# A change to a kernel

A Trainium2 kernel in Tile. Each change is traced through the code before it is run; then its result is given, and at the end why.

## The inputs

From the reference program:

~~~python
D_MODEL = 1024
BATCH = 1
SEQ = 256
DEPTH = 2
N_HEADS = 16
HEAD_DIM = D_MODEL // N_HEADS
ROPE_DIM = HEAD_DIM // 4
ROPE_THETA = 500000.0
ATTN_SCALE = HEAD_DIM ** -0.5
DILATED_PAIRS = ((128, 1), (512, 4), (2048, 16))
N_DIL = len(DILATED_PAIRS)
BAND_BLOCK = 128
MOBA_BLOCK = 256
MOBA_TOPK = 3
MOBA_QCHUNK = 128
D_FF = 2816
CONV_WIDTH = 3
RMS_EPS = 1e-6
N_LAYERS_A = (DEPTH + 1) // 2
N_LAYERS_B = DEPTH // 2
kernel_name = "hybrid_dilated_moba_convffn"
_drawn_inputs = setup_inputs
def setup_inputs(seed: int = 0) -> dict:
    key = jax.random.key(seed)
    ks = jax.random.split(key, 16)
    hd_all = N_HEADS * HEAD_DIM
    def w(k, shape, fan_in):
        return jax.random.normal(k, shape, jnp.float32) * fan_in ** -0.5
    def gain(k, shape):
        return 1.0 + 0.1 * jax.random.normal(k, shape, jnp.float32)
    return {
        'x': jax.random.normal(ks[0], (BATCH, SEQ, D_MODEL), jnp.float32),
        'attn_norm': gain(ks[1], (DEPTH, D_MODEL)),
        'a_w_qkv': w(ks[2], (N_LAYERS_A, D_MODEL, 3 * N_DIL * hd_all), D_MODEL),
        'a_q_norm': gain(ks[3], (N_LAYERS_A, N_DIL, HEAD_DIM)),
        'a_k_norm': gain(ks[4], (N_LAYERS_A, N_DIL, HEAD_DIM)),
        'a_w_o': w(ks[5], (N_LAYERS_A, hd_all, D_MODEL), hd_all),
        'b_w_qkv': w(ks[6], (N_LAYERS_B, D_MODEL, 3 * hd_all), D_MODEL),
        'b_q_norm': gain(ks[7], (N_LAYERS_B, HEAD_DIM)),
        'b_k_norm': gain(ks[8], (N_LAYERS_B, HEAD_DIM)),
        'b_w_o': w(ks[9], (N_LAYERS_B, hd_all, D_MODEL), hd_all),
        'ffn_norm': gain(ks[10], (DEPTH, D_MODEL)),
        'ffn_w_up': w(ks[11], (DEPTH, D_MODEL, 2 * D_FF), D_MODEL),
        'ffn_conv_w': w(ks[12], (DEPTH, CONV_WIDTH, 2 * D_FF), CONV_WIDTH),
        'ffn_conv_b': 0.01 * jax.random.normal(ks[13], (DEPTH, 2 * D_FF), jnp.float32),
        'ffn_w_down': w(ks[14], (DEPTH, D_FF, D_MODEL), D_FF),
    }
def setup_inputs(seed=0):
    import zlib
    import numpy as np
    out = dict(_drawn_inputs(seed))
    spreads = {}
    factors = {'a_q_norm': 2.836,
     'a_k_norm': 2.823,
     'b_q_norm': 3.488,
     'b_k_norm': 3.897,
     'ffn_conv_b': 5.261}
    for name, (base, spread) in spreads.items():
        noise = np.random.default_rng([zlib.crc32(name.encode()), seed]).standard_normal(out[name].shape)
        drawn = base * np.exp(spread * noise) if base else spread * noise
        out[name] = __import__('jax').numpy.asarray(drawn.astype(out[name].dtype))
    for name, factor in factors.items():
        out[name] = (out[name] * factor).astype(out[name].dtype)
    return out
~~~

## The kernel

This version passes the check below.

~~~python
import math
from contextlib import ExitStack
import numpy as np
import concourse.bass as bass
import concourse.tile as tile
from concourse import mybir
from concourse.masks import make_identity
from concourse._compat import with_exitstack
F32 = mybir.dt.float32
F32R = mybir.dt.float32r
I32 = mybir.dt.int32
AF = mybir.ActivationFunctionType
ALU = mybir.AluOpType
AX = mybir.AxisListType
P = 128
D = 1024
S = 256
NH = 16
HD = 64
NG = 3
DFF = 2816
NFB = DFF // P
PK = 8 + 64 + 128 + 2 * 8 * NFB
EPS = 1e-6
HS = 4
SW = HS * HD
NSEC = NH // HS
NEG = -1.0e30
LATE = 2
QB = 8
PAIRS = ((128, 1), (512, 4), (2048, 16))
def r32(ap):
    return ap.bitcast(F32)
@with_exitstack
def trunk_kernel(ctx, tc, x, attn_norm, a_w_qkv, a_w_o, b_w_qkv, b_w_o, ffn_norm, ffn_w_up, ffn_w_down,
                 pack, mask_a, mask_b, out):
    nc = tc.nc
    cp = ctx.enter_context(tc.tile_pool(name="cp", bufs=1))
    wp = ctx.enter_context(tc.tile_pool(name="wp", bufs=1))
    bp = ctx.enter_context(tc.tile_pool(name="bp", bufs=1))
    sp = ctx.enter_context(tc.tile_pool(name="sp", bufs=1))
    ps = ctx.enter_context(tc.tile_pool(name="ps", bufs=1, space=bass.MemoryType.PSUM))
    xr = cp.tile([P, 2, D], F32, name="xr")
    def gain_row(eng, src, l):
        g = cp.tile([P, D], F32, name="gain", bufs=1)
        eng.dma_start(g, src[l:l + 1, :].to_broadcast([P, D]))
        return g
    nc.sync.dma_start(xr[:, 0, :], x[0, 0:P, :])
    gain = gain_row(nc.sync, attn_norm, 0)
    nc.sync.dma_start(xr[:, 1, :], x[0, P:S, :])
    ident = cp.tile([P, P], F32, name="ident")
    make_identity(nc, ident)
    def load_unit(src):
        shape = list(src.shape)
        raw = wp.tile(shape, F32, name="raw", bufs=3)
        if len(shape) > 3 and shape[2] > 1:
            for i in range(shape[1]):
                nc.sync.dma_start(raw[:, i], src[:, i])
        else:
            nc.sync.dma_start(raw, src)
        hi = wp.tile(shape, F32R, name="whi", bufs=8)
        lo = wp.tile(shape, F32R, name="wlo", bufs=8)
        nc.scalar.activation(hi, raw, AF.Copy)
        nc.vector.tensor_sub(lo, raw, r32(hi))
        return hi, lo
    def rsqrt(ssq, n, scale, shape):
        v = sp.tile(shape, F32, name="rs_v", bufs=2)
        nc.vector.tensor_scalar(v, ssq, scale, EPS, op0=ALU.mult, op1=ALU.add)
        yi = sp.tile(shape, I32, name="rs_y", bufs=3)
        nc.vector.tensor_scalar(yi, v.bitcast(I32), -0.5, 1597463007.0, op0=ALU.mult, op1=ALU.add)
        y = yi.bitcast(F32)
        for _ in range(3):
            t = sp.tile(shape, F32, name="rs_t", bufs=3)
            nc.vector.scalar_tensor_tensor(t, y, -0.5, y, op0=ALU.mult, op1=ALU.mult)
            nc.vector.tensor_mul(t, t, v)
            y2 = sp.tile(shape, F32, name="rs_y2", bufs=3)
            nc.vector.scalar_tensor_tensor(y2, t, 1.5, y, op0=ALU.add, op1=ALU.mult)
            y = y2
        return y
    def split_T(dst, k0, c, src_ps):
        cs = slice(c * P, (c + 1) * P)
        s = src_ps.rearrange("p (k t) -> p k t", t=P)
        nc.scalar.activation(dst[:, k0:k0 + 4, 0, cs], s, AF.Copy)
        nc.vector.tensor_sub(dst[:, k0:k0 + 4, 1, cs], s, r32(dst[:, k0:k0 + 4, 0, cs]))
    def norm_T(dst, c, gain):
        acc = sp.tile([P, 2], F32, name="nacc", bufs=2)
        for h in range(2):
            junk = sp.tile([P, 512], F32, name="sq", bufs=2)
            nc.scalar.activation(junk, xr[:, c, h * 512:(h + 1) * 512], AF.Square,
                                 accum_out=acc[:, h:h + 1])
        ssq = sp.tile([P, 1], F32, name="nssq", bufs=2)
        nc.vector.tensor_add(ssq, acc[:, 0:1], acc[:, 1:2])
        r = rsqrt(ssq, 1, 1.0 / D, [P, 1])
        for h in range(2):
            xn = bp.tile([P, 512], F32, name="qk", bufs=4)
            nc.vector.scalar_tensor_tensor(xn, xr[:, c, h * 512:(h + 1) * 512], r,
                                           gain[:, h * 512:(h + 1) * 512], op0=ALU.mult, op1=ALU.mult)
            t = ps.tile([P, 512], F32, name="acc", bufs=3)
            for k in range(4):
                nc.tensor.transpose(t[:, k * P:(k + 1) * P], xn[:, k * P:(k + 1) * P], ident)
            split_T(dst, h * 4, c, t)
    def new_T():
        return cp.tile([P, 8, 2, S], F32R, name="xT", bufs=2)
    xT = new_T()
    norm_T(xT, 0, gain)
    norm_T(xT, 1, gain)
    pk = cp.tile([P, PK], F32, name="pk")
    nc.gpsimd.dma_start(pk, pack)
    mA = cp.tile([P, 1152], F32, name="mA")
    nc.gpsimd.dma_start(mA, mask_a)
    mB = cp.tile([P, 384], F32, name="mB")
    nc.gpsimd.dma_start(mB, mask_b)
    gcol = pk[:, 0:8].rearrange("p (j g) -> p j g", j=2)
    tab = pk[:, 8:72].rearrange("p (c j d) -> p c j d", c=2, j=2)
    gbf = pk[:, 72:200].rearrange("p (m d) -> p m d", d=16)
    cwT = [pk[:, 200 + l * 176:376 + l * 176] for l in range(2)]
    CG = cp.tile([P, 2, 4, 2, 16], F32, name="CG")
    SG = cp.tile([P, 2, 4, 2, 16], F32, name="SG")
    for c in range(2):
        o = CG[:, c].rearrange("p g j d -> p (g j) d")
        nc.gpsimd.tensor_mul(o, tab[:, c, 0:1, :].to_broadcast([P, 8, 16]), gbf)
        o = SG[:, c].rearrange("p g j d -> p (g j) d")
        nc.gpsimd.tensor_mul(o[:, :, 0:8], tab[:, c, 1:2, 0:8].to_broadcast([P, 8, 8]), gbf[:, :, 8:16])
        nc.gpsimd.tensor_mul(o[:, :, 8:16], tab[:, c, 1:2, 8:16].to_broadcast([P, 8, 8]), gbf[:, :, 0:8])
    gqk = cp.tile([P, 4], F32, name="gqk")
    nc.gpsimd.tensor_mul(gqk, gcol[:, 0, :], gcol[:, 1, :])
    nc.gpsimd.memset(gqk[0:16, :], 1.0)
    nc.gpsimd.memset(gqk[64:80, :], 1.0)
    def mm3(acc, T, k, c, hi, lo, first, last):
        cs = slice(c * P, (c + 1) * P)
        nc.tensor.matmul(acc, T[:, k, 0, cs], hi, start=first, stop=False)
        nc.tensor.matmul(acc, T[:, k, 1, cs], hi, start=False, stop=False)
        nc.tensor.matmul(acc, T[:, k, 0, cs], lo, start=False, stop=last)
    def block(T, cols, width):
        acc = [ps.tile([P, 512], F32, name="acc", bufs=3) for _ in range(2)]
        nk = 1024 // width
        for u in range(8 // nk):
            hi, lo = load_unit(cols(u * nk, nk))
            for c in range(2):
                for kk in range(nk):
                    k = u * nk + kk
                    mm3(acc[c][:, 0:width], T, k, c, hi[:, kk], lo[:, kk], k == 0, k == 7)
        return acc
    def attention(xT, w_qkv, ng, g0, mask):
        H3 = ng * NH * HD
        wv = w_qkv.rearrange("(k p) n -> p k n", p=P)
        moff = [0, ng * P]
        aT = new_T()
        def cols(k0, nk, c0, n, stride):
            return bass.AP(tensor=wv.tensor, offset=wv.offset + k0 * P * 3 * H3 + c0,
                           ap=[[3 * H3, P], [P * 3 * H3, nk], [stride, n], [1, SW]])
        def product(c0, n, stride, acc):
            nk = 1024 // (n * SW)
            acc.extend(ps.tile([P, 512], F32, name="acc", bufs=3) for _ in range(2))
            for u in range(8 // nk):
                hi, lo = load_unit(cols(u * nk, nk, c0, n, stride))
                for c in range(2):
                    for kk in range(nk):
                        k = u * nk + kk
                        mm3(acc[c][:, 0:n * SW], xT, k, c, hi[:, kk].rearrange("p j n -> p (j n)"),
                            lo[:, kk].rearrange("p j n -> p (j n)"), k == 0, k == 7)
                if u < 8 // nk - 1:
                    yield
        def qk_block(sec, g, outs):
            acc = []
            yield from product(g * NH * HD + sec * SW, 2, H3, acc)
            ssq = sp.tile([P, 2, 8], F32, name="qssq", bufs=2)
            qk = []
            for c in range(2):
                t = bp.tile([P, 512], F32, name="qk", bufs=4)
                nc.scalar.activation(t, acc[c], AF.Copy)
                sq = sp.tile([P, 512], F32, name="sq", bufs=2)
                nc.scalar.activation(sq, acc[c], AF.Square)
                nc.vector.tensor_reduce(ssq[:, c, :], sq.rearrange("p (h d) -> p h d", d=HD), axis=AX.X,
                                        op=ALU.add)
                qk.append(t)
            late.append(lambda: qk_post(g, qk, ssq, outs))
            yield
        def qk_post(g, qk, ssq, outs):
            rs = rsqrt(ssq, 16, 1.0 / HD, [P, 2, 8])
            for c in range(2):
                t = qk[c]
                t3 = t.rearrange("p (h d) -> p h d", d=HD)
                nc.vector.tensor_mul(t3, t3, rs[:, c, :, None].to_broadcast([P, 8, HD]))
                t4 = t.rearrange("p (j h d) -> p j h d", j=2, d=HD)
                ra = sp.tile([P, 2, HS, 16], F32, name="ra", bufs=2)
                rb = sp.tile([P, 2, HS, 16], F32, name="rb", bufs=2)
                cg = CG[:, c, g0 + g]
                sg = SG[:, c, g0 + g]
                nc.vector.tensor_mul(ra, t4[:, :, :, 0:16], cg[:, :, None, :].to_broadcast([P, 2, HS, 16]))
                for lo_, hi_ in ((0, 8), (8, 0)):
                    nc.vector.tensor_mul(rb[:, :, :, lo_:lo_ + 8], t4[:, :, :, hi_:hi_ + 8],
                                         sg[:, :, None, lo_:lo_ + 8].to_broadcast([P, 2, HS, 8]))
                nc.vector.tensor_add(t4[:, :, :, 0:16], ra, rb)
            for pr in range(HS // 2):
                tp = ps.tile([P, 512], F32, name="acc", bufs=3)
                for j in range(2):
                    for c in range(2):
                        o = j * S + c * P
                        i = j * SW + pr * P
                        nc.tensor.transpose(tp[:, o:o + P], qk[c][:, i:i + P], ident)
                t0 = bp.tile([P, 2, P], F32, name="qkT0", bufs=QB)
                q1 = bp.tile([P, 2, P], F32R, name="qT1", bufs=QB)
                kT = bp.tile([P, 2, S], F32R, name="kT", bufs=QB)
                gk = gqk[:, g0 + g:g0 + g + 1]
                nc.scalar.activation(q1[:, 0], tp[:, P:S], AF.Copy)
                nc.scalar.activation(kT[:, 0], tp[:, S:2 * S], AF.Copy, scale=gk)
                nc.vector.tensor_sub(q1[:, 1], tp[:, P:S], r32(q1[:, 0]))
                nc.vector.scalar_tensor_tensor(kT[:, 1], tp[:, S:2 * S], gk, r32(kT[:, 0]),
                                               op0=ALU.mult, op1=ALU.subtract)
                nc.scalar.activation(t0[:, 0], tp[:, 0:P], AF.Copy)
                nc.scalar.activation(t0[:, 1], tp[:, S:S + P], AF.Copy, scale=gk)
                outs.append((t0, q1, kT))
        def v_block(sec, g, n, outs):
            acc = []
            yield from product(2 * H3 + g * NH * HD + sec * SW, n, NH * HD, acc)
            res = []
            for c in range(2):
                t = bp.tile([P, n * SW], F32, name=f"v{n}", bufs=3)
                nc.scalar.activation(t, acc[c][:, 0:n * SW], AF.Copy)
                res.append(t)
            for i in range(n):
                outs.append([res[c][:, i * SW:(i + 1) * SW] for c in range(2)])
            yield
        steps = []
        for c in range(2):
            m = min(HS, 1024 // (ng * (c + 1) * P))
            steps += [(c, tuple(range(h, h + m))) for h in range(0, HS, m)]
        O, den = {}, {}
        def step(sec, c, heads, qkT, v):
            nb = c + 1
            w = nb * P
            n = ng * w
            tot = n * len(heads)
            nblk = ng * nb
            if heads[0] == 0:
                den[c] = sp.tile([P, HS], F32, name="den", bufs=2)
            Sp = ps.tile([P, 1024], F32, name="S", bufs=1)
            off = {h: (h % 2) * 512 + i // 2 * n if len(heads) > 1 else 0 for i, h in enumerate(heads)}
            for i in range(0, len(heads), 2):
                for g in range(ng):
                    for a, b in ((0, 0), (1, 0), (0, 1))[0:1 if c == 0 else 3]:
                        for h in heads[i:i + 2]:
                            pr, e = divmod(h, 2)
                            rows = slice(e * HD, (e + 1) * HD)
                            t0, q1, kT = qkT[g][pr]
                            o = Sp[:, off[h] + g * w:off[h] + (g + 1) * w]
                            if c == 0:
                                nc.tensor.matmul(o, t0[rows, 0], t0[rows, 1], start=True, stop=True)
                            else:
                                nc.tensor.matmul(o, q1[rows, a], kT[rows, b], start=(a + b == 0), stop=(b == 1))
            sm = bp.tile([P, 1024], F32, name="sm", bufs=2)
            mx = sp.tile([P, len(heads)], F32, name="mx", bufs=3)
            nb_ = sp.tile([P, len(heads)], F32, name="nbias", bufs=3)
            for i, h in enumerate(heads):
                sl = slice(i * n, (i + 1) * n)
                nc.vector.tensor_tensor_reduce(
                    out=sm[:, sl], in0=Sp[:, off[h]:off[h] + n], in1=mask[:, moff[c]:moff[c] + n], op0=ALU.add,
                    op1=ALU.max, scale=1.0, scalar=-3.0e38, accum_out=mx[:, i:i + 1])
                nc.vector.tensor_scalar_mul(nb_[:, i:i + 1], mx[:, i:i + 1], -(HD ** -0.5))
                nc.scalar.activation(sm[:, sl], sm[:, sl], AF.Exp, bias=nb_[:, i:i + 1], scale=HD ** -0.5,
                                     accum_out=den[c][:, h:h + 1])
            yield
            Tp = ps.tile([P, 1024], F32, name="PT", bufs=1)
            for b in range(nblk * len(heads)):
                nc.tensor.transpose(Tp[:, b * P:(b + 1) * P], sm[:, b * P:(b + 1) * P], ident)
            pT = bp.tile([P, 1024], F32, name="pT", bufs=2)
            nc.scalar.activation(pT[:, 0:tot], Tp[:, 0:tot], AF.Copy)
            yield
            if heads[0] == 0:
                O[c] = ps.tile([P, 512], F32, name="O", bufs=1)
            for i, h in enumerate(heads):
                for b in range(nblk):
                    g, kc = divmod(b, nb)
                    bb = i * nblk + b
                    nc.tensor.matmul(O[c][:, h * HD:(h + 1) * HD], pT[:, bb * P:(bb + 1) * P],
                                     v[g][kc][:, h * HD:(h + 1) * HD], start=(b == 0), stop=(b == nblk - 1))
            if heads[-1] == HS - 1:
                rd = sp.tile([P, HS], F32, name="rd", bufs=2)
                nc.vector.reciprocal(rd, den[c])
                at = bp.tile([P, SW], F32, name="at", bufs=1)
                nc.vector.tensor_mul(at.rearrange("p (h d) -> p h d", d=HD),
                                     O[c][:, 0:SW].rearrange("p (h d) -> p h d", d=HD),
                                     rd[:, :, None].to_broadcast([P, HS, HD]))
                tp = ps.tile([P, 512], F32, name="acc", bufs=3)
                for k in range(2):
                    nc.tensor.transpose(tp[:, k * P:(k + 1) * P], at[:, k * P:(k + 1) * P], ident)
                cs = slice(c * P, (c + 1) * P)
                k0 = sec * 2
                s = tp[:, 0:2 * P].rearrange("p (k t) -> p k t", t=P)
                nc.scalar.activation(aT[:, k0:k0 + 2, 0, cs], s, AF.Copy)
                nc.vector.tensor_sub(aT[:, k0:k0 + 2, 1, cs], s, r32(aT[:, k0:k0 + 2, 0, cs]))
        live, pending = [], []
        def tick():
            if pending:
                live.append(step(*pending.pop(0)))
            for s in list(live):
                if next(s, 0) == 0:
                    live.remove(s)
        def drain():
            while pending or live:
                tick()
                yield
        nq, nv = 4 * ng, 2 * ng
        every = (nq + nv) // len(steps)
        pos = 0
        late, due = [], []
        for sec in range(NSEC):
            qk = [[] for _ in range(ng)]
            v = []
            gens = [qk_block(sec, g, qk[g]) for g in range(ng)]
            gens += [v_block(sec, 0, 2, v), v_block(sec, 2, 1, v)] if ng == 3 else [v_block(sec, 0, 1, v)]
            cnt = 0
            for gen in gens:
                for _ in gen:
                    cnt += 1
                    pos += 1
                    while late:
                        due.append((pos + LATE, late.pop()))
                    while due and due[0][0] <= pos:
                        due.pop(0)[1]()
                    if cnt == nq + LATE:
                        pending += [(sec, c, heads, qk, v) for c, heads in steps]
                    if (pos - nq - LATE) % every == 0 and (pending or live):
                        tick()
        return aT, drain()
    def out_proj(aT, rest, w_o, gain, dst):
        wv = w_o.rearrange("(k p) n -> p k n", p=P)
        units = {}
        acc = {}
        def piece(c, n, u0, u1):
            if u0 == 0:
                acc[n] = ps.tile([P, 512], F32, name="acc", bufs=3)
            for u in range(u0, u1):
                if (n, u) not in units:
                    units[n, u] = load_unit(wv[:, 2 * u:2 * u + 2, n * 512:(n + 1) * 512])
                hi, lo = units[n, u]
                for kk in range(2):
                    k = 2 * u + kk
                    mm3(acc[n], aT, k, c, hi[:, kk], lo[:, kk], k == 0, k == 7)
            if u1 == 4:
                sl = xr[:, c, n * 512:(n + 1) * 512]
                nc.vector.tensor_add(sl, acc[n], sl)
        for c in range(2):
            piece(c, 0, 0, 3)
            next(rest, 0)
            piece(c, 1, 0, 3)
            next(rest, 0)
            if c == 1:
                for _ in rest:
                    pass
            piece(c, 0, 3, 4)
            piece(c, 1, 3, 4)
            norm_T(dst, c, gain)
            next(rest, 0)
    def ffn(xT, l, finish):
        wu = ffn_w_up[l].rearrange("(k p) n -> p k n", p=P)
        wd = ffn_w_down[l].rearrange("(b p) n -> p b n", p=P)
        cw = cwT[l]
        dacc = [ps.tile([P, 1024], F32, name=n, bufs=1) for n in ("S", "PT")]
        NTAIL = 2
        NSPLIT = 0
        def up(fb):
            u2 = ps.tile([P, 512], F32, name="acc", bufs=3)
            ws = [load_unit(wu[:, :, j * DFF + fb * P:j * DFF + (fb + 1) * P]) for j in range(2)]
            parts = ((slice(0, P),), (slice(P, S),)) if fb < NSPLIT else ((slice(0, S),),)
            for part in parts:
                for j in range(2):
                    hi, lo = ws[j]
                    for ts in part:
                        o = u2[:, j * S + ts.start:j * S + ts.stop]
                        for k in range(8):
                            nc.tensor.matmul(o, hi[:, k], xT[:, k, 0, ts], start=(k == 0), stop=False)
                            nc.tensor.matmul(o, hi[:, k], xT[:, k, 1, ts], start=False, stop=False)
                            nc.tensor.matmul(o, lo[:, k], xT[:, k, 0, ts], start=False, stop=(k == 7))
            t2 = bp.tile([P, 2, S], F32, name="qk", bufs=4)
            for j in range(2):
                b = j * NFB + fb
                u = u2[:, j * S:(j + 1) * S]
                t = t2[:, j]
                nc.scalar.activation(t, u, AF.Identity, bias=cw[:, 132 + b:133 + b], scale=cw[:, 88 + b:89 + b])
                nc.vector.scalar_tensor_tensor(t[:, 1:S], u[:, 0:S - 1], cw[:, 44 + b:45 + b], t[:, 1:S],
                                               op0=ALU.mult, op1=ALU.add)
                nc.vector.scalar_tensor_tensor(t[:, 2:S], u[:, 0:S - 2], cw[:, b:b + 1], t[:, 2:S],
                                               op0=ALU.mult, op1=ALU.add)
            a2 = sp.tile([P, 2, S], F32, name="sq", bufs=2)
            nc.scalar.activation(a2[:, 0], t2[:, 0], AF.Silu)
            nc.vector.tensor_mul(a2[:, 1], a2[:, 0], t2[:, 1])
            ah = bp.tile([P, 2, S], F32R, name="kT", bufs=QB)
            nc.scalar.activation(ah[:, 0], a2[:, 1], AF.Copy)
            nc.vector.tensor_sub(ah[:, 1], a2[:, 1], r32(ah[:, 0]))
            return ah, load_unit(wd[:, fb, :])
        def down(fb, ah, w, c):
            cs = slice(c * P, (c + 1) * P)
            hi, lo = w
            for n in range(2):
                o = dacc[c][:, n * 512:(n + 1) * 512]
                ns = slice(n * 512, (n + 1) * 512)
                nc.tensor.matmul(o, ah[:, 0, cs], hi[:, ns], start=(fb == 0), stop=False)
                nc.tensor.matmul(o, ah[:, 1, cs], hi[:, ns], start=False, stop=False)
                nc.tensor.matmul(o, ah[:, 0, cs], lo[:, ns], start=False, stop=(fb == NFB - 1))
        LAG = 1
        res = {}
        for fb in range(NFB + LAG):
            if fb < NFB:
                res[fb] = up(fb)
            d = fb - LAG
            if 0 <= d < NFB - NTAIL:
                for c in range(2):
                    down(d, *res.pop(d), c) if c == 1 else down(d, *res[d], c)
        for c in range(2):
            for d in range(NFB - NTAIL, NFB):
                down(d, *res[d], c)
            finish(c, dacc[c])
    aT, rest = attention(xT, a_w_qkv[0], NG, 0, mA)
    gain = gain_row(nc.gpsimd, ffn_norm, 0)
    xT = new_T()
    out_proj(aT, rest, a_w_o[0], gain, xT)
    gain = gain_row(nc.gpsimd, attn_norm, 1)
    xT2 = new_T()
    def fin0(c, acc):
        for n in range(2):
            sl = xr[:, c, n * 512:(n + 1) * 512]
            nc.vector.tensor_add(sl, acc[:, n * 512:(n + 1) * 512], sl)
        norm_T(xT2, c, gain)
    ffn(xT, 0, fin0)
    aT, rest = attention(xT2, b_w_qkv[0], 1, 3, mB)
    gain = gain_row(nc.gpsimd, ffn_norm, 1)
    xT = new_T()
    out_proj(aT, rest, b_w_o[0], gain, xT)
    def fin1(c, acc):
        for n in range(2):
            sl = xr[:, c, n * 512:(n + 1) * 512]
            nc.vector.tensor_add(sl, acc[:, n * 512:(n + 1) * 512], sl)
            nc.sync.dma_start(out[0, c * P:(c + 1) * P, n * 512:(n + 1) * 512], sl)
    ffn(xT, 1, fin1)
_INS = ["x", "attn_norm", "a_w_qkv", "a_w_o", "b_w_qkv", "b_w_o", "ffn_norm", "ffn_w_up", "ffn_w_down"]
def _rope():
    f = np.float32
    inv = f(500000.0) ** (-np.arange(0, 16, 2, dtype=f) / f(16))
    ang = np.arange(S, dtype=f)[:, None] * inv.astype(f)[None, :]
    cos, sin = np.cos(ang).astype(f), np.sin(ang).astype(f)
    return np.stack([np.concatenate([cos, cos], 1), np.concatenate([-sin, sin], 1)], 1)
def _pack(a_q_norm, a_k_norm, b_q_norm, b_k_norm, ffn_conv_w, ffn_conv_b):
    g = np.stack([np.concatenate([a_q_norm[0], b_q_norm]), np.concatenate([a_k_norm[0], b_k_norm])])
    col = np.tile(g.transpose(2, 0, 1).reshape(HD, 8), (2, 1))
    tab = _rope().reshape(2, P, 32).transpose(1, 0, 2).reshape(P, 64)
    rows = np.broadcast_to(g[:, :, 0:16].transpose(1, 0, 2).reshape(1, 128), (P, 128))
    taps = np.concatenate([ffn_conv_w, ffn_conv_b[:, None]], 1).reshape(2, 4 * 2 * NFB, P)
    return np.concatenate([col, tab, rows, taps[0].T, taps[1].T], 1)
def _constants():
    f = np.float32
    t = np.arange(S)[:, None]
    s = np.arange(S)[None, :]
    d = t - s
    ms = [(d >= 0) & (d % dil == 0) & (d <= w) for w, dil in PAIRS]
    add = [np.where(m, f(0), f(NEG)).astype(f) for m in ms]
    mask_a = np.concatenate([m[:P, :P] for m in add] + [m[P:, :] for m in add], 1)
    caus = np.where(d >= 0, f(0), f(NEG)).astype(f)
    mask_b = np.concatenate([caus[:P, :P], caus[P:, :]], 1)
    return {"mask_a": mask_a, "mask_b": mask_b}
def kernel(**inputs):
    import concourse.bacc as _bacc
    from concourse.bass_utils import run_bass_kernel_spmd as _run
    nc = _bacc.Bacc("TRN2", target_bir_lowering=False, num_devices=1)
    arrays, args = {}, []
    inputs = {k: np.asarray(v) for k, v in inputs.items()}
    small = ("a_q_norm", "a_k_norm", "b_q_norm", "b_k_norm", "ffn_conv_w", "ffn_conv_b")
    more = {"pack": _pack(*(inputs[k] for k in small)), **_constants()}
    for name in _INS + list(more):
        a = np.ascontiguousarray(more[name] if name in more else inputs[name])
        arrays[f"in_{name}_dram"] = a
        args.append(nc.dram_tensor(f"in_{name}_dram", a.shape, mybir.dt.from_np(a.dtype), kind="ExternalInput").ap())
    args.append(nc.dram_tensor("out_0_dram", (1, S, D), F32, kind="ExternalOutput").ap())
    with tile.TileContext(nc) as tc:
        trunk_kernel(tc, *args)
    r = _run(nc, [arrays], core_ids=[0])
    return r.results[0]["out_0_dram"]
~~~

## The check

Each version is built for the chip and then run in the instruction-level simulator with its race detector on. The run must end, and the outputs must be finite and agree with the reference within bounds. A version can fail by a data race, a semaphore race, a deadlock, NaN or inf, wrong values, a read of memory that it has not written, or a refusal by the build. The simulator fills memory that was never written with NaN and refuses most reads of bytes that still belong to an earlier tile. Tile gives a tile its slot at its first write; tiles of one tag take their slots in the order in which the code first writes them, while other ready work may be reordered; a deadlock over slots is found when the kernel is built.

## Change 1, to the kernel above

~~~diff
--- before.py
+++ after.py
@@ -63,18 +63,20 @@
         nc.scalar.activation(hi, raw, AF.Copy)
         nc.vector.tensor_sub(lo, raw, r32(hi))
         return hi, lo
-    def rsqrt(ssq, n, scale, shape):
+    def rsqrt(ssq, scale, shape):
+        e = nc.gpsimd
         v = sp.tile(shape, F32, name="rs_v", bufs=2)
-        nc.vector.tensor_scalar(v, ssq, scale, EPS, op0=ALU.mult, op1=ALU.add)
+        e.tensor_scalar(v, ssq, scale, EPS, op0=ALU.mult, op1=ALU.add)
         yi = sp.tile(shape, I32, name="rs_y", bufs=3)
-        nc.vector.tensor_scalar(yi, v.bitcast(I32), -0.5, 1597463007.0, op0=ALU.mult, op1=ALU.add)
+        e.tensor_scalar(yi, v.bitcast(I32), -0.5, 1597463007.0, op0=ALU.mult, op1=ALU.add)
         y = yi.bitcast(F32)
         for _ in range(3):
             t = sp.tile(shape, F32, name="rs_t", bufs=3)
-            nc.vector.scalar_tensor_tensor(t, y, -0.5, y, op0=ALU.mult, op1=ALU.mult)
-            nc.vector.tensor_mul(t, t, v)
+            e.tensor_mul(t, y, y)
+            e.tensor_mul(t, t, v)
+            e.tensor_scalar(t, t, -0.5, 1.5, op0=ALU.mult, op1=ALU.add)
             y2 = sp.tile(shape, F32, name="rs_y2", bufs=3)
-            nc.vector.scalar_tensor_tensor(y2, t, 1.5, y, op0=ALU.add, op1=ALU.mult)
+            e.tensor_mul(y2, t, y)
             y = y2
         return y
     def split_T(dst, k0, c, src_ps):
@@ -90,7 +92,7 @@
                                  accum_out=acc[:, h:h + 1])
         ssq = sp.tile([P, 1], F32, name="nssq", bufs=2)
         nc.vector.tensor_add(ssq, acc[:, 0:1], acc[:, 1:2])
-        r = rsqrt(ssq, 1, 1.0 / D, [P, 1])
+        r = rsqrt(ssq, 1.0 / D, [P, 1])
         for h in range(2):
             xn = bp.tile([P, 512], F32, name="qk", bufs=4)
             nc.vector.scalar_tensor_tensor(xn, xr[:, c, h * 512:(h + 1) * 512], r,
@@ -177,7 +179,7 @@
             late.append(lambda: qk_post(g, qk, ssq, outs))
             yield
         def qk_post(g, qk, ssq, outs):
-            rs = rsqrt(ssq, 16, 1.0 / HD, [P, 2, 8])
+            rs = rsqrt(ssq, 1.0 / HD, [P, 2, 8])
             for c in range(2):
                 t = qk[c]
                 t3 = t.rearrange("p (h d) -> p h d", d=HD)
@@ -358,7 +360,7 @@
         wd = ffn_w_down[l].rearrange("(b p) n -> p b n", p=P)
         cw = cwT[l]
         dacc = [ps.tile([P, 1024], F32, name=n, bufs=1) for n in ("S", "PT")]
-        NTAIL = 2
+        NTAIL = 4
         NSPLIT = 0
         def up(fb):
             u2 = ps.tile([P, 512], F32, name="acc", bufs=3)
~~~

### Trace

1. The diff, hunk by hunk.
 - `rsqrt` loses the parameter `n` and gets `e = nc.gpsimd`. All its ops move to that engine, on tags rs_v (2), rs_y (3), rs_t (3) and rs_y2 (3). Each `scalar_tensor_tensor` pair is respelled as `tensor_mul`, `tensor_mul`, `tensor_scalar`, `tensor_mul`.
 - The call in `norm_T` drops the 1; shape [P, 1].
 - The call in `qk_post` drops the 16; shape [P, 2, 8].
 - `NTAIL` goes from 2 to 4. This touches the lifetimes of `ah` (tag kT, 8) and of the down weights (whi and wlo, 8 each), plus the order of writes to `dacc` (S and PT).

2. Call signatures. The two printed calls are `rsqrt(ssq, 1.0 / D, [P, 1])` and `rsqrt(ssq, 1.0 / HD, [P, 2, 8])`. Both match `(ssq, scale, shape)`. `n` was not used in the body, and no third call exists.

3. Arithmetic. The old iteration was t = -0.5·y·y, t = t·v, y2 = (t + 1.5)·y. The new one is t = y·y, t = t·v, t = -0.5·t + 1.5, y2 = t·y. Algebraically they agree, with rounding differences of a few ulp. Can y·y overflow? The mean square v is of order 1, so y is near 1. Even at v = EPS, y is about 1000 and y·y about 1e6. It stays finite.

4. The seed. `yi` reads `v.bitcast(I32)` and writes int32 as bits·(-0.5) + 1597463007. For v near 1 the bits are 1065353216, giving about 1064786399, inside int32. In fp32 that rounds to a multiple of 64, which perturbs the mantissa by about 1e-5. The Trainium skill's GPSIMD reference says the ordinary elementwise path there computes in fp32, with exact integers only for an all-32-bit-integer TENSOR_TENSOR add. A different rounding of the conversion would shift the seed by a few bits. Three Newton steps take a 3.4% seed error to about 2e-3, then about 5e-6, then below fp32 precision, so the seed detail vanishes.

5. Does any new Pool operand sit in PSUM? `ssq` in `norm_T` is tile nssq from `sp`. `ssq` in `qk_post` is tile qssq from `sp`, written by `tensor_reduce` from `sq`, also `sp`. v, yi, t and y2 are all `sp`. No PSUM operand reaches Pool. The tensors are fp32 or int32, at most 16 elements, with immediate scalars. The kernel already issues `nc.gpsimd.tensor_mul`; `tensor_scalar` with two immediates is new on that engine, and its builder is not printed.

6. Ordering on Pool. `e.tensor_mul(t, t, v)` writes exactly the elements it reads, on the same partitions, so each core reads its own 16 partitions. The skill's warning concerns a Pool instruction reading partitions that another core wrote, and every operand here starts at partition 0 and spans 128. Tile also records the read-after-write and emits waits. Consumers on VectorE (`r` as scalar, `rs` as broadcast) read the tile y2 across engines, which is a tracked dependency.

7. Slots in `rsqrt`. One call first-writes one rs_v, one rs_y, three rs_t and three rs_y2. The first y2 reads t and yi; the second reads the first y2. At most two y2 are live within a call, plus the result held by an earlier call: three slots. Two `norm_T` calls back to back: the first call's final y2 frees after its two `xn` ops, which depend only on xr, gain and r. Progress never needs the second call. The tile counts match those before the change.

8. Could the Pool queue block itself? The queue also carries `gain_row(nc.gpsimd, ...)` into tag gain, bufs=1. That DMA waits for readers of the old gain, the `xn` ops, which now wait on Pool's rsqrt. For the second gain row, the rsqrt ops of `out_proj`'s two `norm_T` calls precede the DMA in the code. The `xn` ops must be scheduled before the slot is released, and the rsqrt ops before them, so the DMA cannot be queued ahead of what it waits for. `pk`, `mA` and `mB` are issued after the first two `norm_T` calls, and those need none of them. No cycle.

9. NTAIL by hand, NFB = 22, LAG = 1. fb=0: up(0), d=-1, nothing. fb=1: up(1), then down 0 for c=0 and c=1 with a pop. fb=10: up(10), down 9. fb=18: up(18), down 17, the last in the loop since d < 18. fb=19, 20, 21: up only. fb=22: d=21, skipped. The tail runs d=18..21 for c=0, finish(0), then d=18..21 for c=1, finish(1). Every d is done once per c; start falls at fb==0 and stop at 21, in order. `res[18..21]` are never popped, so no KeyError.

10. Are eight whi slots enough? Each up makes three tiles: two up units, then one down unit. After wd18 come u19a, u19b, wd19, u20a, u20b, wd20, u21a, u21b, wd21. Held at up(21): wd18, wd19, wd20 plus u21a and u21b = 5, then wd21 = 6, against 8. Slots come from a free pool, so this fits. wlo counts the same.

11. What if slots rotated strictly instead? Then u21b, eighth after wd18, would want wd18's slot, whose last reader is down(18, c=1). down(18, 1) needs only ah18, wd18 and down(17, 1) on the PT accumulator; it does not need up(21) or finish(0). That ready work could be scheduled first. Only strict rotation with frozen engine order would lock. The base kernel speaks against that pair: `qk_post` first-writes two acc tiles while a product already holds two of three, so rotation would hand the second a slot that the product's later matmuls still need.

12. Other held tags. kT: ah18..21 are 4 of 8. raw frees after its split. u2 (acc, 3) and t2 (qk, 4) are finished within up. fin0's `norm_T` takes acc and qk after up(21). The next attention loads with four whi held and four free, and its matmuls wait on xT2, which depends on the tail and not on those loads.

13. PSUM banks. Both `dacc` tiles keep two banks each. down for c=1 writes PT while fin0 reads S, as separate tiles. No new bank sharing appears, and no tile grew, so space is unchanged.

14. Weighing. No certain fault emerges. The riskiest new access is the unpopped wd18 across `load_unit` in up(19)..up(21), closed by `hi = wp.tile(shape, F32R, name="whi", bufs=8)` against six live. Next is Pool's int32 `tensor_scalar`, closed by the three Newton steps. The forecast is a pass, with remaining doubt on slot policy and on Pool's acceptance of the new op.

Verdict before the run: it passes the check (chance of passing: 87 in 100).

### Result

The version passed the check.

## Why change 1 passed

A near version was refused by the build:

~~~text
ValueError: I-93: Engine Pool is invalid for TensorScalarPtr instruction. Must be DVE. A scalar_tensor_tensor runs only on the Vector engine (DVE), and the compiler refuses the program. Use nc.vector.scalar_tensor_tensor
  line 477, in kernel: trunk_kernel(tc, *args)
  line 106, in trunk_kernel: norm_T(xT, 0, gain)
  line 94, in norm_T: r = rsqrt(ssq, 1.0 / D, [P, 1])
  line 75, in rsqrt: e.scalar_tensor_tensor(t, y, -0.5, y, op0=ALU.mult, op1=ALU.mult)
~~~

From that version to this one:

~~~diff
--- before.py
+++ after.py
@@ -73,8 +73,9 @@
         for _ in range(3):
             t = sp.tile(shape, F32, name="rs_t", bufs=3)
-            e.scalar_tensor_tensor(t, y, -0.5, y, op0=ALU.mult, op1=ALU.mult)
+            e.tensor_mul(t, y, y)
             e.tensor_mul(t, t, v)
+            e.tensor_scalar(t, t, -0.5, 1.5, op0=ALU.mult, op1=ALU.add)
             y2 = sp.tile(shape, F32, name="rs_y2", bufs=3)
-            e.scalar_tensor_tensor(y2, t, 1.5, y, op0=ALU.add, op1=ALU.mult)
+            e.tensor_mul(y2, t, y)
             y = y2
         return y
~~~

The easiest place to break is the choice of engine in `rsqrt`. With `e = nc.gpsimd`, every op in the body must be one that Pool can issue. The old iteration used two `scalar_tensor_tensor` calls. The near version kept them as `e.scalar_tensor_tensor(t, y, -0.5, y, ...)` and was refused: "Engine Pool is invalid for TensorScalarPtr instruction. Must be DVE." That rule comes from the message. In the kernel before the change the same ops were safe because they were written `nc.vector.scalar_tensor_tensor`.

This version spells them as `e.tensor_mul(t, y, y)`, `e.tensor_scalar(t, t, -0.5, 1.5, op0=ALU.mult, op1=ALU.add)` and `e.tensor_mul(y2, t, y)`. The value is still y·(1.5 − 0.5·v·y²). The build accepted `tensor_scalar` with two immediates on Pool.

Pool also has no access to PSUM, as the Trainium skill's GPSIMD reference says. Every operand here (`ssq`, `v`, `yi`, `t`, `y2`) comes from the SBUF pool `sp`. All start at partition 0 with the same 128 partitions, so each core reads only its own 16 partitions: values it wrote itself, or `ssq`, which the Vector engine wrote and Tile orders.

`NTAIL = 4` keeps d = 18 to 21 for the tail. At most six `whi` tiles are needed at up(21), against `bufs=8`, and all four `down` calls for each `c` still run in order, from 18 to the `stop` at 21.

On a chip. No chip run of this version is shown, and a pass in the simulator leaves that open.

The trace in hindsight. The forecast was right. Step 5 decided it: no Pool operand lies in PSUM, and `tensor_scalar` with two immediates was named as the new op there. It left that op's legality open, on a builder that is not printed; the pass settles this for the build. The trace listed the respelling in step 1 but did not say that it is what keeps the kernel buildable, which the near version shows. Recounted, steps 9 and 10 hold: d = 18 to 21 skipped in the loop, and five then six `whi` tiles held of eight. Step 11's strict rotation was an assumption about the builder; the pass shows no deadlock but does not by itself identify the slot policy. Step 4's seed, 1064786399, recounts correctly.

To carry over. When a helper moves from the Vector engine to GpSimd, check each instruction in it against what Pool accepts, `scalar_tensor_tensor` first, as well as whether any operand lies in PSUM.
